# A change to a kernel

A Trainium2 kernel in raw Bass. Each change is traced through the code before it is run; then its result is given, and at the end why.

## The inputs

From the reference program:

~~~python
D_MODEL = 1024
BATCH = 1
SEQ = 256
DEPTH = 2
CTX_LEN = 256
GRID_W = 64
HG_HEADS = 4
HG_DK = 128
HG_DV = 128
HG_WIDTH = HG_HEADS * HG_DK
POOL_WINDOWS = (2, 4, 8, 16)
POOL_GROUPS = len(POOL_WINDOWS)
POOL_WIDTH = 512
POOL_GD = POOL_WIDTH // POOL_GROUPS
D_FF = 2816
CHUNK = 64
N_MOD = 9
EPS = 1e-6
IN_SIZES = (HG_WIDTH, HG_WIDTH, HG_WIDTH, HG_HEADS * HG_DV, HG_HEADS * HG_DV, POOL_WIDTH, D_MODEL, D_MODEL)
IN_COLS = sum(IN_SIZES)
IN_SPLITS = tuple(int(s) for s in np.cumsum(IN_SIZES)[:-1])
kernel_name = 'hgrn2_pool_macaron_hybrid'
_drawn_inputs = setup_inputs
def setup_inputs(seed: int = 0) -> dict:
    key = jax.random.key(seed)
    ks = jax.random.split(key, 19)
    nrm = lambda k, shape, s: jax.random.normal(k, shape, jnp.float32) * s
    return {
        'x': nrm(ks[0], (BATCH, SEQ, D_MODEL), 1.0),
        'c': nrm(ks[1], (BATCH, D_MODEL), 1.0),
        'ctx': nrm(ks[2], (BATCH, CTX_LEN, D_MODEL), 1.0),
        'c_ctx': nrm(ks[3], (D_MODEL,), 1.0),
        'ada_w': nrm(ks[4], (DEPTH, D_MODEL, N_MOD * D_MODEL), D_MODEL ** -0.5),
        'ada_b': nrm(ks[5], (DEPTH, N_MOD * D_MODEL), 0.02),
        'norm_w': 1.0 + nrm(ks[6], (DEPTH, 3, D_MODEL), 0.02),
        'ffn_wg': nrm(ks[7], (DEPTH, 2, D_MODEL, D_FF), D_MODEL ** -0.5),
        'ffn_wu': nrm(ks[8], (DEPTH, 2, D_MODEL, D_FF), D_MODEL ** -0.5),
        'ffn_wd': nrm(ks[9], (DEPTH, 2, D_FF, D_MODEL), D_FF ** -0.5),
        'w_in': nrm(ks[10], (DEPTH, D_MODEL, IN_COLS), D_MODEL ** -0.5),
        'lower_bounds': nrm(ks[11], (2, DEPTH, HG_WIDTH), 0.5),
        'hg_norm_w': 1.0 + nrm(ks[12], (DEPTH, HG_HEADS * HG_DV), 0.02),
        'pool_w': nrm(ks[13], (DEPTH, POOL_GROUPS, POOL_GD, POOL_GD), POOL_GD ** -0.5),
        'pool_scale': 1.0 + nrm(ks[14], (DEPTH, POOL_WIDTH), 0.02),
        'w_branch_a': nrm(ks[15], (DEPTH, HG_HEADS * HG_DV, D_MODEL), (HG_HEADS * HG_DV) ** -0.5),
        'w_branch_b': nrm(ks[16], (DEPTH, POOL_WIDTH, D_MODEL), POOL_WIDTH ** -0.5),
        'w_out': nrm(ks[17], (DEPTH, D_MODEL, D_MODEL), D_MODEL ** -0.5),
        'final_norm_w': 1.0 + nrm(ks[18], (D_MODEL,), 0.02),
    }
def setup_inputs(seed=0):
    import zlib
    import numpy as np
    out = dict(_drawn_inputs(seed))
    spreads = {}
    factors = {'ctx': 5.795,
     'c_ctx': 4.887,
     'norm_w': 2.801,
     'lower_bounds': 8.0,
     'hg_norm_w': 8.0,
     'pool_scale': 6.244,
     'final_norm_w': 2.903}
    for name, (base, spread) in spreads.items():
        noise = np.random.default_rng([zlib.crc32(name.encode()), seed]).standard_normal(out[name].shape)
        drawn = base * np.exp(spread * noise) if base else spread * noise
        out[name] = __import__('jax').numpy.asarray(drawn.astype(out[name].dtype))
    for name, factor in factors.items():
        out[name] = (out[name] * factor).astype(out[name].dtype)
    return out
~~~

## The kernel

This version passes the check below. Parts that the changes do not touch are left out, as marked.

~~~python
from contextlib import ExitStack
import numpy as np
import concourse.bass as bass
import concourse.mybir as mybir
from concourse.alu_op_type import AluOpType as ALU
ACT = mybir.ActivationFunctionType
F32 = mybir.dt.float32
F32R = mybir.dt.float32r
BF16 = mybir.dt.bfloat16
U8 = mybir.dt.uint8
P = 128
D = 1024
ND = D // P
TOK = 256
ALL = 2 * TOK
NLAYER = 2
NMOD = 9
NF = 2816 // P
PARTS = (8, 8, 6)
NH = 4
# ... lines 21 to 23 left out
EPS = 1e-6
UNIT = 1024
RING = 4
AHEAD = 3
START = 2 * ND
# ... lines 29 to 36 left out
ROW_BANK = (6, 7, 3, 4)
LAST_NORM = 3 * NLAYER - 1
FFN_UNITS = 2 * NF + len(PARTS) * ND
MIX_UNITS = 4 + 4 + 3 * 6 + 6 + 2 * ND + ND
LAYER_UNITS = 2 * FFN_UNITS + MIX_UNITS
LAST_UNITS = 2 * NF + NF
N_UNITS = START + NLAYER * LAYER_UNITS - FFN_UNITS + LAST_UNITS
# ... lines 44 to 64 left out
def program(nc, resid_in, c_in, c_cols_in, cols_in, poolw_in, box_in, masks_in, ident_in, fin_in, weights, adaw, gate_dram, out):
    with ExitStack() as stack:
        sem = lambda name: stack.enter_context(nc.semaphore(name))
# ... lines 68 to 90 left out
        S, T, A, AX, scan_at = [], [], [], [], []
# ... lines 92 to 116 left out
        h_tok, _ = sb("h_tok", [P, 2, D], F32, v_at)
        gate_rows, _ = sb("gate_rows", [P, D], F32, sig_a_at)
        fin_rows, _ = sb("fin_rows", [P, D], F32, sig_a_at + 4096)
        out_tok, _ = sb("out_tok", [P, 2, D], F32, sig_a_at + 8192)
        gated, _ = sb("gated", [P, 2, 512], F32, scan_at[1])
        head_t, _ = sb("head_t", [P, 2, ALL])
        r_cols, _ = sb("r_cols", [P, 2, ALL // P])
# ... lines 124 to 129 left out
        lb_e, _ = sb("lb_e", [P, 4, NLAYER * 2 * NH])
# ... lines 131 to 133 left out
        ident, _ = sb("ident", [P, P])
        ones, _ = sb("ones", [P, P])
        eps_c, _ = sb("eps_c", [P, 1])
# ... lines 137 to 139 left out
        bank = [stack.enter_context(nc.psum_tensor(f"bank{i}", [P, 512], F32)) for i in range(8)]
# ... lines 141 to 144 left out
        s_used = sem("units_multiplied")
# ... lines 146 to 167 left out
        s_diag = sem("diag_ready")
        s_bc = sem("rstd_spread")
# ... lines 170 to 197 left out
        s_phi = sem("p_hi_ready")
        s_plo = sem("p_lo_ready")
        s_sgb = sem("sig_b_out")
        s_mt = sem("merge_a")
        s_mg = sem("branches_merged")
# ... lines 203 to 208 stand in the diff
        s_fh = sem("final_residual")
        s_fsq = sem("final_squares")
        s_fb = sem("final_bias")
        s_fstd = sem("final_std")
        s_frec = sem("final_rstd")
        s_fw = sem("final_weighted")
        s_fin_a = sem("out_rows_scalar")
        s_fin_v = sem("out_rows_vector")
# ... lines 217 to 220 left out
        def streams(ntok):
            return range(ntok // TOK)
        def span(s):
            return slice(s * TOK, (s + 1) * TOK)
        block = stack.enter_context(nc.Block())
        @block.sync
        def _(sp):
# ... lines 228 to 235 left out
            with sp.Fori(START // RING + 1, N_UNITS // RING) as i:
                for j in range(RING):
                    sp.wait_ge(s_used, i * RING + (j - RING + 1))
                    sp.dma_start(raw[:, j, :], weights[bass.ds(i * RING + j, 1)].rearrange("a p n -> (a p) n")
                                 ).then_inc(s_raw[j], 16)
            i = N_UNITS // RING
            for j in range(N_UNITS % RING):
                sp.wait_ge(s_used, i * RING + (j - RING + 1))
                sp.dma_start(raw[:, j, :], weights[i * RING + j]).then_inc(s_raw[j], 16)
            for t in range(2):
                sp.wait_ge(s_fin_v, t + 1)
                sp.dma_start(out[:, t, 512:D], out_tok[:, t, 512:D]).then_inc(s_out, 16)
            sp.wait_ge(s_out, 16 * 4)
        @block.gpsimd
        def _(pool):
            pool.memset(ones[:], 1.0).then_inc(s_const, 1)
            pool.memset(eps_c[:], EPS).then_inc(s_const, 1)
# ... lines 253 to 257 left out
            def load(first, count):
                with pool.Fori(first // 2, (first + count) // 2) as i:
# ... lines 260 to 265 left out
                for s in range(2):
                    pool.dma_start(box[s][:], box_in[s]).then_inc(s_box, 16)
                pool.dma_start(poolw[:], poolw_in[layer]).then_inc(s_box, 16)
            ahead = ADA[(0, "mix")][0] + 6
            load(2, ahead - 2)
# ... lines 271 to 289 stand in the diff
                if unit_wait is not None:
                    pe.wait_ge(s_lo, unit_wait - START)
                for k in range(k0, k1):
                    if chunk_wait is not None:
                        pe.wait_ge(chunk_wait[0], chunk_wait[1] + k + 1)
                    first = k == k0 if start is None else start and k == k0
                    last = k == k1 - 1 if stop is None else stop and k == k1 - 1
                    pe.matmul(ps, w_hi[:, slot, k, :], hi(k), start=first, stop=False)
                    pe.matmul(ps, w_hi[:, slot, k, :], lo(k), start=False, stop=False)
                    mm = pe.matmul(ps, w_lo[:, slot, k, :], hi(k), start=False, stop=last)
                if done:
                    mm.then_inc(s_used, 1)
            def totals(ps, squares, nt):
                for t in range(nt // P):
                    mm = pe.matmul(ps[:, t:t + 1], squares[:, t * P:(t + 1) * P], ones[:, 0:1],
                                   start=True, stop=True)
                return mm
            def start_columns():
                pe.wait_ge(s_load, 32)
                for b in range(START):
                    if b % 4 == 0:
                        pe.wait_ge(s_rows, b // 4 + 1)
                    mm = pe.matmul(bank[0][:, 2 * b:2 * b + 2], start_rows[0:2, b // 4, b % 4 * P:(b % 4 + 1) * P],
                                   ident[0:2, 0:2], start=True, stop=True)
                mm.then_inc(s_cols, 1)
            def keep_busy(n, count):
                if n in (0, LAST_NORM):
# ... lines 317 to 331 stand in the diff
                for s in range(nstream):
                    for t in range(2):
# ... lines 334 to 340 stand in the diff
                        mm = pe.matmul(bank[4 + 2 * s][:, t:t + 1], sq[:, 1, s * TOK + t * P:s * TOK + (t + 1) * P],
                                       ones[:, 0:1], start=False, stop=True, skip_group_check=True)
                    mm.then_inc(s_ssq, 1)
# ... lines 344 to 356 stand in the diff
                at = u_count(n_norm)
                side_by_side = 5 if nt == ALL else 4
                if nt == ALL:
                    pe.wait_ge(s_ufirst, n_norm + 1)
# ... lines 361 to 381 left out
                for g in range(AHEAD):
                    for k in range(side_by_side, ND):
# ... lines 384 to 388 left out
                        mm = pe.matmul(bank[g][:, 0:nt], w_hi[:, g, k, :], u_lo[:, k, 0:nt], start=False,
                                       stop=(k == ND - 1), skip_group_check=True)
                    mm.then_inc(s_used, 1)
            def down_rows(part, n, base, hid):
                if part == 0:
                    pe.wait_ge(s_htok, 4)
                last_part = part == len(PARTS) - 1
                for u in range(n):
                    half_of, j = u // (n // 2), u % (n // 2)
# ... lines 398 to 401 left out
                    for kk, t in cells:
                        f = 2 * j + kk
                        if half_of == 0 and t == 0:
                            pe.wait_ge(s_hid_lo, hid + f + 1)
                        ps = bank[4 + 2 * half_of + t]
                        ts = slice(t * P, (t + 1) * P)
                        wh = view(w_hi, u % RING * UNIT + kk * 512, [1, 512])
                        wl = view(w_lo, u % RING * UNIT + kk * 512, [1, 512])
                        pe.matmul(ps[:], hid_hi[:, f, ts], wh, start=(part == 0 and f == 0), stop=False,
                                  skip_group_check=True)
                        pe.matmul(ps[:], hid_hi[:, f, ts], wl, start=False, stop=False, skip_group_check=True)
                        mm = pe.matmul(ps[:], hid_lo[:, f, ts], wh, start=False, stop=(last_part and f == n - 1),
                                       skip_group_check=True)
                        if last_part and u == n - 1 and t == 0 and kk == 1:
                            mm.then_inc(s_down, 1)
                    mm.then_inc(s_used, 1)
            def ffn(layer, which, n_norm):
# ... lines 419 to 423 left out
                hid, res = hid_count(layer, which), res_count(layer, which)
                def up(i, b):
                    pe.wait_ge(s_up_free, i * 2 + (hid + b + 1))
                    for j in (2 * b, 2 * b + 1):
                        half(bank[j][:, 0:ntok], j, 0, ND, hi, lo, i * 4 + (base + j + 1), done=True)
                for part, n in enumerate(PARTS):
                    if part == 0:
# ... lines 431 to 437 stand in the diff
                        up(i, 1)
                    base += 2 * n
                    if n_norm == LAST_NORM:
                        down_rows(part, n, base, hid)
                        base += n
                        hid += n
                        continue
                    with pe.Fori(0, ND // 4) as i:
                        for j in range(4):
                            pe.wait_ge(s_res, i * 4 + (res + j + 1))
                            half(bank[4 + j][:, 0:ntok], j % RING, 0, n, hh, hl, i * 4 + (base + j + 1),
                                 (s_hid_lo, hid) if j == 0 else None, done=True)
                    base += ND
                    hid += n
                    res += ND
            def scan_step(layer, head, step):
# ... lines 454 to 459 left out
                tiles = range(2 * (ffn_tok(layer, 1) // TOK))
                if step == STEP_STATE:
                    for a in range(2):
                        k0 = TOK + a * P
                        pe.matmul(ps[:, a * TOK:(a + 1) * TOK], Sh[:, 0, k0:k0 + P], Sh[:, 2, 0:TOK],
                                  start=True, stop=False)
                        mm = pe.matmul(ps[:, a * TOK:(a + 1) * TOK], Sh[:, 3, k0:k0 + P], Sh[:, 1, 0:TOK],
                                       start=False, stop=True)
                elif step == STEP_CROSS:
                    for t in tiles:
                        here, there = t * P, (t ^ 1) * P
                        key, query = (0, 2) if t % 2 == 0 else (3, 1)
                        mm = pe.matmul(ps[:, here:here + P], Sh[:, key, here:here + P],
                                       Sh[:, query, there:there + P], start=True, stop=True)
                else:
                    for t in tiles:
                        if step == 0:
                            mm = pe.matmul(ps[:, t * P:(t + 1) * P], Sh[:, 2, t * P:(t + 1) * P],
# ... lines 478 to 480 left out
                        mm = pe.matmul(ps[:, here], mixed[:, step % 2, 0, here], mixed[:, step % 2, 1, here],
                                       start=True, stop=True)
                mm.then_inc(s_score, 1)
            def head_out(layer, head):
# ... lines 485 to 493 left out
                for a in range(2):
                    mm = pe.matmul(o[:, 0:TOK], vh(2 + a), AX[par][:, a, :], start=False, stop=(a == 1))
                if ffn_tok(layer, 1) == ALL:
                    for a in range(2):
                        mm = pe.matmul(o[:, TOK:ALL], vh(2 + a), A[par][:, 1, a * TOK:(a + 1) * TOK],
                                       start=(a == 0), stop=(a == 1))
                mm.then_inc(s_av, 1)
            def head_total(layer, head):
                n = layer * NH + head
                pe.wait_ge(s_hsq, n + 1)
                totals(bank[6], head_t[:, 0, :], ffn_tok(layer, 1)).then_inc(s_hss, 1)
            def head_spread(layer, head):
# ... lines 506 to 508 left out
                pe.matmul(bank[6][:, 0:nt], ones[:], head_t[:, 0, 0:nt], start=True, stop=True).then_inc(s_hbc, 1)
            def natural(banks, unit, j, ntile, half_of=(0, 2), u_wait=None, n_norm=None, bank_wait=None):
# ... lines 511 to 513 left out
                for kk in range(*half_of):
# ... lines 515 to 531 left out
                    for t in range(ntile):
                        ts = slice(t * P, (t + 1) * P)
                        mm = pe.matmul(bank[banks[t]][:], u_lo[:, k, ts], wh, start=False, stop=(k == ND - 1))
                if half_of[1] == 2:
                    mm.then_inc(s_used, 1)
            def mixer(layer, n_norm):
# ... lines 538 to 602 left out
                for g in range(NG):
                    for s in streams(nt):
                        for a in range(2):
                            mm = pe.matmul(bank[g][:, span(s)], pv[:, 2 * s + a, g * P:(g + 1) * P],
                                           box[s][:, a, g, :], start=(a == 0), stop=(a == 1))
                    mm.then_inc(s_dmm, 1)
# ... lines 609 to 645 left out
            for u in range(START):
# ... lines 647 to 649 left out
                for q in range(2):
                    mm = pe.matmul(bank[2 * m + q][0:2, :], c_cols[:, k, :],
                                   start_w[k // 4][:, u % ND, q * 512:(q + 1) * 512],
                                   start=(k == 0), stop=(k == ND - 1))
                mm.then_inc(s_used, 1)
# ... lines 655 to 662 left out
        def _(act):
            tables = [0]
            def split_next(base, i, j):
                act.wait_ge(s_used, i * 4 + (base + j - RING + 1) if i is not None else base + j - RING + 1)
                landed = (base + j - START) // RING + 1
                act.wait_ge(s_raw[j % RING], ((i + landed) if i is not None else landed) * 16)
                act.activation(view(w_hi, (j % RING) * UNIT, [1, UNIT]), raw[:, j % RING, :], ACT.Copy
# ... lines 670 to 684 left out
                        act.wait_ge(s_rlast, n)
                    else:
                        act.wait_ge(s_res, 4 + res + d + 1)
                    act.activation(sq[:, 1, span(s)], h[:, d, span(s)], ACT.Square).then_inc(s_sq, 1)
            def load_sqrt():
# ... lines 690 to 701 stand in the diff
                for d in range(ND):
                    for s in streams(nt):
                        act.wait_ge(s_nt, 2 * ND * n + 2 * d + (s + 1) * 2 * TOK // nt)
                        ins = act.activation(u_hi[:, d, span(s)], norm_t[:, d % 4, span(s)], ACT.Identity,
                                             bias=shift_c[:, s, d:d + 1])
                        if d == 0 and s == 0 and nt == ALL:
# ... lines 708 to 718 stand in the diff
                if n_norm == 0:
                    act.wait_ge(s_cland, 16)
                    act.activation(silu_c[:], silu_c[:], ACT.Silu).then_inc(s_silu_c, 1)
                base = ffn_base(layer, which)
# ... lines 723 to 742 stand in the diff
                    res = res_count(layer, which) + part * ND
                    if to_norm:
                        load_sqrt()
                        for d in range(ND):
                            split_next(base + d // 4 * 4, None, d % 4 + AHEAD)
                            square(n_norm + 1, d, res)
                    else:
                        with act.Fori(0, rounds) as i:
# ... lines 751 to 753 left out
            def proj(layer, head, which, ps, nt):
# ... lines 755 to 761 left out
                else:
                    act.activation(T[par][:, which - 1, :], ps[:], ACT.Sigmoid).then_inc(s_proj, 1)
                    act.activation(S[par][:, 0 if which == 1 else 3, :], ps[:], ACT.Sigmoid, scale=-1.0
                                   ).then_inc(s_proj, 1)
            def mix_directions(n, step, nt):
# ... lines 767 to 769 left out
                for m, (array, other) in enumerate(((0, 3), (1, 2))):
                    ins = act.activation(view(mixed, (step % 2 * 2 + m) * ALL, [2 * hb, nt // (2 * hb)], [hb, 2], [1, hb]),
                                         view(S[n % 2], array * ALL, [2 * hb, nt // (2 * hb)],
                                              [(other - array) * ALL + hb, 2], [1, hb]), ACT.Copy)
                ins.then_inc(s_mix, 1)
            def head_std(n, nt):
                act.wait_ge(s_hss, n + 1)
                act.activation(r_cols[:, 1, 0:nt // P], bank[6][:, 0:nt // P], ACT.Sqrt, bias=eps_c[:],
                               scale=1.0 / P).then_inc(s_hstd, 1)
            def head_hi(layer, head, nt):
                act.wait_ge(s_at, layer * NH + head + 1)
                act.activation(a_hi[:, head, 0:nt], head_t[:, 1, 0:nt], ACT.Copy).then_inc(s_ahi, 1)
            def mixer(layer, n_norm):
# ... lines 783 to 785 left out
                for j in range(4):
                    if j == 3:
                        split_next(base, None, j + AHEAD)
                        act.wait_ge(s_used, base + 4)
# ... lines 790 to 795 left out
                for j in range(4):
                    split_next(base, None, j + AHEAD)
                    act.wait_ge(s_used, base + j + 1)
                    proj(layer, 0, j, bank[4 + j], nt if j in (0, 3) else ALL)
                base += 4
                for head in range(NH):
                    n = layer * NH + head
                    par = head % 2
                    for piece in range(12):
# ... lines 805 to 809 left out
                        if piece % 2:
                            act.wait_ge(s_used, base + j + 1)
# ... lines 812 to 831 left out
                        elif piece == NSTEP:
# ... lines 833 to 835 left out
                            act.activation(head_t[:, 0, 0:nt], bank[7][:, 0:nt], ACT.Square).then_inc(s_hsq, 1)
# ... lines 837 to 842 left out
                def gate_b(ps, b, unit_used):
                    act.wait_ge(s_used, unit_used)
# ... lines 845 to 848 left out
                for g in range(NG):
                    act.wait_ge(s_dmm, layer * NG + g + 1)
                    act.activation(dpool[:, g, 0:nt], bank[g][:, 0:nt], ACT.Copy).then_inc(s_dout, 1)
# ... lines 852 to 869 left out
                with act.Fori(0, ND // 2 - 1) as i:
# ... lines 871 to 877 left out
                load_sqrt()
                for d in range(ND):
                    split_next(base + d // 4 * 4, None, d % 4 + AHEAD)
                    square(n_norm + 1, d, res_count(layer, 0) + len(PARTS) * ND)
            act.dma_start(cols[:], cols_in).then_inc(s_load, 16)
            act.dma_start(ident[:], ident_in).then_inc(s_load, 16)
# ... lines 884 to 886 left out
            act.activation(lb_e[:, 1, :], lb_e[:, 0, :], ACT.Exp).then_inc(s_silu_c, 1)
# ... lines 888 to 897 left out
            def scaled_rows(t):
                act.wait_ge(s_fw, t + 1)
                act.wait_ge(s_frec, t + 1)
                act.activation(out_tok[:, t, 0:512], out_tok[:, t, 0:512], ACT.Copy, scale=r_cols[:, 1, 2 + t:3 + t]
# ... lines 902 to 919 stand in the diff
        def _(dve):
            chain = [0]
            def link(ins):
                chain[0] += 1
                ins.then_inc(s_chain, 1)
                dve.wait_ge(s_chain, chain[0])
            def split_lo(base, i, j):
                dve.wait_ge(s_hi, i * 4 + (base + j + 1 - START) if i is not None else base + j + 1 - START)
                dve.tensor_tensor(view(w_lo, (j % RING) * UNIT, [1, UNIT]), raw[:, j % RING, :],
                                  view(w_hi, (j % RING) * UNIT, [1, UNIT]).bitcast(F32), ALU.subtract
                                  ).then_inc(s_lo, 1)
            def ada_pair(pair, first, cells=range(2)):
                for j in cells:
                    dve.wait_ge(s_aland[j], (pair + first // 2 + 1) * 16)
                    for s in range(2):
                        dve.wait_ge(s_ada, pair * 4 + (2 * (first + j) + s + 1))
                        dve.scalar_tensor_tensor(
                            out=junk[:, s, :], in0=ada_raw[:, j, :], scalar=1.0, in1=silu_c[:, s, :],
                            op0=ALU.mult, op1=ALU.mult,
                            accum_out=mod[:, s, bass.ds(pair * 2 + (START + first + j), 1)]).then_inc(s_ada, 1)
# ... lines 940 to 944 left out
            def norm_columns(layer, k0, norm_i):
                if layer or k0:
                    dve.wait_ge(s_ada, 2 + 2 * ((layer * NMOD + k0 + 2) * ND - START))
                link(dve.tensor_tensor(scale_c[:], mod_of(layer, k0 + 1), column(cols, k0 + 1, layer), ALU.add))
                link(dve.scalar_tensor_tensor(out=scale_c[:], in0=scale_c[:], scalar=1.0,
                                              in1=view(cols, C_NORM + (layer * 3 + norm_i) * ND, [0, 2], [1, ND]),
                                              op0=ALU.add, op1=ALU.mult))
                link(dve.tensor_tensor(shift_c[:], mod_of(layer, k0), column(cols, k0, layer), ALU.add))
            def gate_columns(layer, k, factor):
                dve.wait_ge(s_ada, 2 + 2 * ((layer * NMOD + k + 1) * ND - START))
                link(dve.tensor_tensor(gate_c[:], mod_of(layer, k), column(cols, k, layer), ALU.add))
                link(dve.tensor_scalar(gate_c[:], gate_c[:], factor, None, ALU.mult))
            def spread(std, into, offset, nt):
# ... lines 958 to 962 left out
            def add_squares(n, d):
# ... lines 964 to 969 left out
                dve.tensor_tensor(sq_sum[:, 0:nt], sq_sum[:, 0:nt], sq[:, d % 2, 0:nt], ALU.add).then_inc(s_sqs, 1)
            def norm(n):
                nt = norm_tok(n)
                for s in streams(nt):
                    dve.wait_ge(s_std, stream_count(n) + s + 1)
                    spread(r_cols[:, 0, 2 * s:2 * s + 2], diag, s * TOK, TOK).then_inc(s_diag, 1)
                if n == 0:
                    dve.wait_ge(s_cols, 1)
                    link(dve.tensor_copy(mod[:, :, 0:START], view(bank[0], 0, [1, 2], [2, START])))
                    norm_columns(0, 0, 0)
                    for j in range(AHEAD):
                        split_lo(START, None, j)
                def scaled(d):
                    for s in streams(nt):
                        if d == 0:
                            dve.wait_ge(s_bc, stream_count(n) + s + 1)
                        dve.scalar_tensor_tensor(out=norm_t[:, d % 4, span(s)], in0=h[:, d, span(s)],
                                                       scalar=scale_c[:, s, d:d + 1], in1=bank[5 + 2 * s][:, 0:TOK],
                                                       op0=ALU.mult, op1=ALU.mult).then_inc(s_nt, 2 * TOK // nt)
                def low(d):
                    dve.wait_ge(s_uhi, u_count(n) + d + 1)
                    for s in streams(nt):
                        ins = dve.scalar_tensor_tensor(out=u_lo[:, d, span(s)], in0=norm_t[:, d % 4, span(s)],
                                                       scalar=shift_c[:, s, d:d + 1],
                                                       in1=u_hi[:, d, span(s)].bitcast(F32),
                                                       op0=ALU.add, op1=ALU.subtract)
# ... lines 996 to 1001 left out
            def residual(d, ps, nt, last=False):
                for s in streams(nt):
                    hd = h[:, bass.ds(d, 1), span(s)].rearrange("p a n -> p (a n)")
                    ins = dve.scalar_tensor_tensor(
                        out=hd, in0=ps[:, span(s)],
                        scalar=gate_c[:, s, bass.ds(d, 1)], in1=hd, op0=ALU.mult, op1=ALU.add)
# ... lines 1008 to 1013 stand in the diff
                norm(n_norm)
                if n_norm == 0:
                    dve.wait_ge(s_silu_c, 3)
                    dve.wait_ge(s_mland, 16)
                    link(dve.tensor_copy(masks[:], masks_f[:]))
                base = ffn_base(layer, which)
                hid = hid_count(layer, which)
                last_ffn = layer == NLAYER - 1 and which == 1
                ada_at = ADA.get((layer, f"ffn{which}"), (None, 0))[0]
                for part, n in enumerate(PARTS):
                    with dve.Fori(0, n // 2) as i:
                        for b in range(2):
                            split_lo(base, i, 2 * b + AHEAD)
                            dve.wait_ge(s_silu, i * 2 + (hid + b + 1))
                            dve.tensor_tensor(hid_t[:, b, 0:nt], silu_t[:, b, 0:nt], bank[2 * b + 1][:, 0:nt],
                                              ALU.mult).then_inc(s_up_free, 1)
                            dve.wait_ge(s_hid_hi, i * 2 + (hid + b + 1))
# ... lines 1031 to 1035 left out
                            split_lo(base, i, 2 * b + AHEAD + 1)
                        if ada_at is not None:
                            ada_pair(i, ada_at)
                    base += 2 * n
                    hid += n
                    if ada_at is not None:
# ... lines 1042 to 1049 stand in the diff
                                split_lo(base, i, j + AHEAD)
                        base += n
                        continue
                    if part == 0:
                        gate_columns(layer, k0 + 2, 0.5)
                    rounds = ND // 4
                    to_norm = part == len(PARTS) - 1
                    if to_norm:
# ... lines 1058 to 1061 left out
                        for d in range(ND):
                            dve.wait_ge(s_used, base + d + 1)
                            residual(d, bank[4 + d % 4], nt, d == ND - 1)
                            split_lo(base + d // 4 * 4, None, d % 4 + AHEAD)
                            add_squares(n_norm + 1, d)
                    else:
                        with dve.Fori(0, rounds) as i:
                            for j in range(4):
                                dve.wait_ge(s_used, i * 4 + (base + j + 1))
                                residual(i * 4 + j, bank[4 + j], nt)
                                split_lo(base, i, j + AHEAD)
# ... lines 1073 to 1077 left out
            def prepare_head(layer, head):
# ... lines 1079 to 1083 left out
                for d in range(2):
                    dve.tensor_scalar(T[par][:, d, :], T[par][:, d, :], one_of(d), lb_of(d), ALU.mult, ALU.add)
# ... lines 1086 to 1091 left out
            def prepare_step(n, step):
                Sh, Th = S[n % 2], T[n % 2]
                nt = ffn_tok(n // NH, 1)
                if step == 1:
                    link(dve.tensor_tensor(Sh[:, 2, 0:nt], Sh[:, 1, 0:nt], Th[:, 0, 0:nt], ALU.mult))
                    dve.tensor_tensor(Sh[:, 1, 0:nt], Sh[:, 1, 0:nt], Th[:, 1, 0:nt], ALU.mult).then_inc(s_prep, 1)
# ... lines 1098 to 1121 left out
            def head_diag(n, nt):
                dve.wait_ge(s_hstd, n + 1)
                spread(r_cols[:, 1, 0:nt // P], head_t, 0, nt).then_inc(s_hdg, 1)
# ... lines 1125 to 1132 left out
            def merge(layer, head, step):
# ... lines 1134 to 1137 left out
                if step == 0:
                    dve.tensor_tensor(dst, src, view(ident, 0, [0, ns], [0, 2], [1, P]), ALU.mult).then_inc(s_merge, 1)
# ... lines 1140 to 1142 left out
            def mixer(layer, n_norm):
# ... lines 1144 to 1198 left out
                dve.wait_ge(s_used, base)
# ... lines 1200 to 1220 left out
                def merge_branches(i, b, at):
                    dve.wait_ge(s_used, i * 4 + (base + at + 1))
# ... lines 1223 to 1225 left out
                    dve.tensor_tensor(mix_t[:, b, 1, 0:nt], sig_b[:, b, 0:nt], bank[4 * b + 2][:, 0:nt],
                                      ALU.mult).then_inc(s_mt, 1)
                    dve.wait_ge(s_mt, i * 2 + (layer * ND + b + 1))
                    dve.tensor_tensor(sa, mix_t[:, b, 0, 0:nt], mix_t[:, b, 1, 0:nt], ALU.add).then_inc(s_mg, 1)
# ... lines 1230 to 1252 left out
                if layer == NLAYER - 1:
                    dve.wait_ge(s_ada, 2 + 2 * ((layer * NMOD + NMOD) * ND - START))
                    at0 = (layer * NMOD + NMOD - 1) * ND
                    link(dve.tensor_tensor(lb_e[:, 0, 0:ND], mod[:, 0, at0:at0 + ND],
                                           cols[:, C_ADAB + at0:C_ADAB + at0 + ND], ALU.add))
                    dve.tensor_scalar(lb_e[:, 0, 0:ND], lb_e[:, 0, 0:ND], 0.5, None, ALU.mult).then_inc(s_gf, 1)
                for d in range(ND):
                    dve.wait_ge(s_used, base + d + 1)
                    residual(d, bank[OUT_BANK[d % 4]], nt, d == ND - 1)
                    split_lo(base + d // 4 * 4, None, d % 4 + AHEAD)
# ... lines 1263 to 1271 left out
            cell = lambda t, l: view(lb_e, t * NLAYER * 2 * NH + l * NH, [NLAYER * NH, 2], [1, NH])
            one = lambda t: view(lb_e, t * NLAYER * 2 * NH, [NH, 2], [1, NH])
            link(dve.tensor_tensor(one(2), low(0), low(1), ALU.max))
            for l in range(NLAYER):
                link(dve.tensor_tensor(cell(0, l), low(l), one(2), ALU.subtract))
            dve.wait_ge(s_silu_c, 2)
            link(dve.tensor_tensor(one(3), cell(1, 0), cell(1, 1), ALU.add))
            link(dve.reciprocal(one(3), one(3)))
            for l in range(NLAYER):
                link(dve.tensor_tensor(cell(0, l), cell(1, l), one(3), ALU.mult))
            link(dve.tensor_tensor(lb[:, :, 0, :], cell(0, 0), cell(0, 0), ALU.subtract))
            link(dve.tensor_tensor(lb[:, :, 1, :], cell(0, 0), cell(0, 1), ALU.add))
            link(dve.tensor_tensor(lb[:, :, 1, :], lb[:, :, 1, :], cell(0, 0), ALU.subtract))
            link(dve.tensor_scalar(one_lb[:], lb[:], -1.0, 1.0, ALU.mult, ALU.add))
            for d in range(ND):
                add_squares(0, d)
            for b in range(4):
                dve.wait_ge(s_used, START - 1 + b // 2)
                dve.tensor_copy(start_rows[0:2, b, :], bank[b][0:2, :]).then_inc(s_rows, 1)
            n_norm = 0
            for layer in range(NLAYER):
                ffn(layer, 0, n_norm)
# ... lines 1294 to 1328 stand in the diff
    return (2 * layer + which) * NF
def res_count(layer, which):
    return layer * (2 * len(PARTS) + 1) * ND + which * (len(PARTS) + 1) * ND
def norm_res(n):
    return res_count(n // 3, 0) + (0, len(PARTS) * ND, (len(PARTS) + 1) * ND)[n % 3]
# ... lines 1334 to 1337 left out
def norm_tok(n):
    return ALL if n < 3 * NLAYER - 1 else TOK
def u_count(n):
    return ND * (n + n // 3 + (n % 3 == 2))
def kernel(x, c, ctx, c_ctx, ada_w, ada_b, norm_w, ffn_wg, ffn_wu, ffn_wd, w_in, lower_bounds,
# ... lines 1343 to 1354 left out
    def ffn_units(l, n):
        units, f0 = [], 0
        gate, up = columns(wg[l, n]), columns(wu[l, n])
        for size in PARTS:
# ... lines 1359 to 1423 left out
    args.append(nc.dram_tensor("gate_dram", (ND, P), F32).ap())
# ... lines 1425 to 1428 left out
~~~

## The check

Each version is built for the chip and then run in the instruction-level simulator with its race detector on. The run must end, and the outputs must be finite and agree with the reference within bounds. A version can fail by a data race, a semaphore race, a deadlock, NaN or inf, wrong values, a read of memory that it has not written, or a refusal by the build. The simulator fills memory that was never written with NaN and refuses most reads of bytes that still belong to an earlier tile. The race detector takes semaphore waits and drains, with what follows from them, as order. Queue order serves between TensorE's matmuls and transposes, except in the row-tile case below; on another engine it does not order a compute instruction's write after an earlier compute instruction's read, whatever the distance. It also counts as data races, when nothing orders them, two engines on one PSUM bank and 32-partition quadrant, reads included; two matmuls from different row tiles of one tiling mode into one bank and quadrant; and two Pool instructions in which different Q7 cores both read or both write the same 16 partitions, the cores being counted from each operand's start partition. A wait on an engine's compute instruction covers its earlier compute instructions. Most reads of SBUF or PSUM bytes last written under another tensor's name are refused, padding included.

## Change 1, to the kernel above

~~~diff
--- before.py
+++ after.py
@@ -203,6 +203,7 @@
         s_tr = sem("residual_transposed")
         s_htok = sem("residual_rows_out")
         s_gf = sem("last_gate_ready")
+        s_grow = sem("last_gate_row_out")
         s_gd = sem("last_gate_stored")
         s_frows = sem("last_rows_landed")
         s_down = sem("first_tile_done")
@@ -271,19 +272,13 @@
             mixer_tables(0)
             load(ahead, N_ADA - ahead)
             mixer_tables(1)
-            pool.wait_ge(s_gf, 1)
-            pool.dma_start(gate_dram.rearrange("d p -> p d"), lb_e[:, 0, 0:ND], allow_slow_non_contiguous=True).then_inc(s_gd, 16)
+            pool.wait_ge(s_grow, 1)
+            pool.dma_start(gate_dram[:, :], head_t[0:ND, 0, 0:P]).then_inc(s_gd, 16)
             pool.wait_ge(s_gd, 16)
             pool.wait_ge(s_used, ffn_base(NLAYER - 1, 1))
             pool.dma_start(gate_rows[:], gate_dram.rearrange("d p -> (d p)").partition_broadcast(P)
                            ).then_inc(s_frows, 16)
             pool.dma_start(fin_rows[:], fin_in.partition_broadcast(P)).then_inc(s_frows, 16)
-            pool.wait_ge(s_frows, 32)
-            for n in range(3):
-                pool.wait_ge(s_fh, n + 1)
-                at_n = slice(512 * (n // 2), 512 * (n // 2) + 512)
-                pool.tensor_tensor(out_tok[:, n % 2, at_n], h_tok[:, n % 2, at_n], fin_rows[:, at_n], ALU.mult
-                                   ).then_inc(s_fw, 1)
         @block.tensor
         def _(pe):
             def half(ps, slot, k0, k1, hi, lo, unit_wait, chunk_wait=None, done=False, start=None, stop=None):
@@ -317,15 +312,20 @@
                     return
                 for _ in range(count):
                     pe.matmul(bank[3][:, 0:P], ones[:], ident[:], start=True, stop=True)
-            def residual_rows(n, group):
+            def residual_rows(n, first, last):
                 if n != LAST_NORM:
                     return
-                for b in group:
-                    t, half_of = ROW_BANK.index(b) % 2, ROW_BANK.index(b) // 2
-                    for d in range(4):
-                        mm = pe.matmul(bank[b][:, d * P:(d + 1) * P], h[:, 4 * half_of + d, t * P:(t + 1) * P], ident[:],
-                                       start=True, stop=True)
-                    mm.then_inc(s_tr, 1)
+                if first == 0:
+                    pe.wait_ge(s_gf, 1)
+                    pe.matmul(bank[0][0:ND, 0:P], lb_e[:, 0, 0:ND], ident[:], start=True, stop=True
+                              ).then_inc(s_tr, 1)
+                for m in range(first, last):
+                    b, d = ROW_BANK[m // 4], m % 4
+                    t, half_of = m // 4 % 2, m // 8
+                    mm = pe.matmul(bank[b][:, d * P:(d + 1) * P], h[:, 4 * half_of + d, t * P:(t + 1) * P], ident[:],
+                                   start=True, stop=True)
+                    if d == 3:
+                        mm.then_inc(s_tr, 1)
             def norm_total(n):
                 nstream = norm_tok(n) // TOK
                 pe.wait_ge(s_sqs, (ND - 2) * (n + 1))
@@ -334,7 +334,7 @@
                         pe.matmul(bank[4 + 2 * s][:, t:t + 1], sq_sum[:, s * TOK + t * P:s * TOK + (t + 1) * P],
                                   ones[:, 0:1], start=(t == 0), stop=False, skip_group_check=True)
                 keep_busy(n, KEEP_BUSY[0])
-                residual_rows(n, (6,))
+                residual_rows(n, 0, 5)
                 for s in range(nstream):
                     pe.wait_ge(s_sq, sq_count(n) + ND + s)
                     for t in range(2):
@@ -344,13 +344,13 @@
                 if n == 0:
                     start_columns()
                 keep_busy(n, KEEP_BUSY[1])
-                residual_rows(n, (7,))
+                residual_rows(n, 5, 9)
                 for s in range(nstream):
                     pe.wait_ge(s_diag, stream_count(n) + s + 1)
                     pe.matmul(bank[5 + 2 * s][:, 0:TOK], ones[:], view(diag, s * TOK, [1, TOK]), start=True, stop=True
                               ).then_inc(s_bc, 1)
                 keep_busy(n, KEEP_BUSY[2])
-                residual_rows(n, (3, 4))
+                residual_rows(n, 9, 16)
             def abreast(nt, unit, n_norm):
                 for g in range(AHEAD):
                     pe.wait_ge(s_lo, unit - START + g)
@@ -431,7 +431,7 @@
                         pe.wait_ge(s_up_free, hid + 2)
                         abreast(ntok, base + 1, n_norm)
                         if n_norm == LAST_NORM:
-                            pe.wait_ge(s_htok, 1)
+                            pe.wait_ge(s_htok, 3)
                         half(bank[3][:, 0:ntok], 3, 0, ND, hi, lo, base + 4, done=True)
                     with pe.Fori(int(part == 0), n // 2) as i:
                         up(i, 0)
@@ -690,12 +690,21 @@
                 tables[0] += 1
                 act.activation(sqrt_junk[:], eps_c[:], ACT.Sqrt).then_inc(s_table, 1)
                 act.wait_ge(s_table, tables[0])
+            def rows_out(n):
+                act.wait_ge(s_tr, n + 2)
+                act.activation(h_tok[:, n % 2, 512 * (n // 2):512 * (n // 2) + 512], bank[ROW_BANK[n]][:], ACT.Copy
+                               ).then_inc(s_htok, 1)
             def norm(n):
                 nt = norm_tok(n)
                 for s in streams(nt):
                     act.wait_ge(s_ssq, stream_count(n) + s + 1)
                     act.activation(r_cols[:, 0, 2 * s:2 * s + 2], bank[4 + 2 * s][:, 0:2], ACT.Sqrt, bias=eps_c[:],
                                    scale=1.0 / D).then_inc(s_std, 1)
+                if n == LAST_NORM:
+                    act.wait_ge(s_tr, 1)
+                    act.activation(head_t[0:ND, 0, 0:P], bank[0][0:ND, 0:P], ACT.Copy).then_inc(s_grow, 1)
+                    rows_out(0)
+                    rows_out(1)
                 if n == 0:
                     for j in range(AHEAD):
                         split_next(START, None, j)
@@ -708,11 +717,7 @@
                             ins.then_inc(s_ufirst, 1)
                     ins.then_inc(s_uhi, 1)
                 if n == LAST_NORM:
-                    for b in (3, 6, 7, 4):
-                        t, half_of = ROW_BANK.index(b) % 2, ROW_BANK.index(b) // 2
-                        act.wait_ge(s_tr, ROW_BANK.index(b) + 1)
-                        act.activation(h_tok[:, t, 512 * half_of:512 * half_of + 512], bank[b][:], ACT.Copy
-                                       ).then_inc(s_htok, 1)
+                    rows_out(2)
             def ffn(layer, which, n_norm):
                 nt = ffn_tok(layer, which)
                 norm(n_norm)
@@ -723,20 +728,28 @@
                 hid = hid_count(layer, which)
                 last_ffn = layer == NLAYER - 1 and which == 1
                 for part, n in enumerate(PARTS):
-                    with act.Fori(0, n // 2) as i:
+                    def pair(i, base=base, hid=hid):
                         for b in range(2):
                             split_next(base, i, 2 * b + AHEAD)
+                            if last_ffn and part == 0 and b == 0 and isinstance(i, int):
+                                rows_out(3)
                             act.wait_ge(s_used, i * 4 + (base + 2 * b + 2))
                             act.activation(silu_t[:, b, 0:nt], bank[2 * b][:, 0:nt], ACT.Silu).then_inc(s_silu, 1)
                             act.wait_ge(s_up_free, i * 2 + (hid + b + 3))
                             act.activation(hid_hi[:, bass.ds(i * 2 + b, 1), 0:nt].rearrange("p a n -> p (a n)"),
                                            hid_t[:, b, 0:nt], ACT.Copy).then_inc(s_hid_hi, 1)
                             split_next(base, i, 2 * b + AHEAD + 1)
+                    peeled = int(last_ffn and part == 0)
+                    if peeled:
+                        pair(0)
+                    with act.Fori(peeled, n // 2) as i:
+                        pair(i)
                     base += 2 * n
                     hid += n
                     rounds = ND // 4
                     to_norm = part == len(PARTS) - 1
                     if last_ffn and to_norm:
+                        load_sqrt()
                         for j in range(n - AHEAD):
                             split_next(base, None, j + AHEAD)
                         return
@@ -902,18 +915,20 @@
                                ).then_inc(s_fin_a, 1)
                 act.wait_ge(s_fin_a, t + 1)
                 act.dma_start(out[:, t, 0:512], out_tok[:, t, 0:512]).then_inc(s_out, 16)
-            load_sqrt()
             for n in range(4):
                 t, half_of = n % 2, n // 2
                 act.wait_ge(s_fh, n + 1)
                 act.activation(junk[:, t, 512 * half_of:512 * half_of + 512],
                                h_tok[:, t, 512 * half_of:512 * half_of + 512], ACT.Square,
                                accum_out=r_cols[:, 0, n:n + 1]).then_inc(s_fsq, 1)
+                act.wait_ge(s_fsq, n + 1)
                 if half_of:
-                    act.wait_ge(s_fsq, n + 1)
                     act.wait_ge(s_fb, t + 1)
                     act.activation(r_cols[:, 1, 2 + t:3 + t], r_cols[:, 0, n:n + 1], ACT.Sqrt,
                                    bias=r_cols[:, 1, t:t + 1], scale=1.0 / D).then_inc(s_fstd, 1)
+                else:
+                    act.activation(r_cols[:, 1, t:t + 1], r_cols[:, 0, n:n + 1], ACT.Identity, bias=eps_c[:],
+                                   scale=1.0 / D).then_inc(s_fb, 1)
             for t in range(2):
                 scaled_rows(t)
         @block.vector
@@ -1008,6 +1023,11 @@
                     if last and s == 0 and nt == ALL:
                         ins.then_inc(s_rlast, 1)
                 ins.then_inc(s_res, 1)
+            def final_residual(n):
+                t, half_of = n % 2, n // 2
+                at_n = slice(512 * half_of, 512 * half_of + 512)
+                link(dve.tensor_tensor(gated[:, t, :], bank[4 + n][:], gate_rows[:, at_n], ALU.mult))
+                dve.tensor_tensor(h_tok[:, t, at_n], h_tok[:, t, at_n], gated[:, t, :], ALU.add).then_inc(s_fh, 1)
             def ffn(layer, which, n_norm):
                 nt = ffn_tok(layer, which)
                 k0 = 6 * which
@@ -1042,8 +1062,14 @@
                         ada_at += n
                     if last_ffn:
                         if part == len(PARTS) - 1:
-                            for j in range(n - AHEAD):
-                                split_lo(base, None, j + AHEAD)
+                            split_lo(base, None, AHEAD)
+                            split_lo(base, None, AHEAD + 1)
+                            dve.wait_ge(s_htok, 4)
+                            dve.wait_ge(s_frows, 32)
+                            dve.wait_ge(s_used, base + n // 2)
+                            final_residual(0)
+                            split_lo(base, None, AHEAD + 2)
+                            final_residual(1)
                             return
                         with dve.Fori(0, n // 4) as i:
                             for j in range(4):
@@ -1294,35 +1320,24 @@
                 mixer(layer, n_norm + 1)
                 ffn(layer, 1, n_norm + 2)
                 n_norm += 3
-            def final_residual(n):
-                t, half_of = n % 2, n // 2
-                at_n = slice(512 * half_of, 512 * half_of + 512)
-                link(dve.tensor_tensor(gated[:, t, :], bank[4 + n][:], gate_rows[:, at_n], ALU.mult))
-                dve.tensor_tensor(h_tok[:, t, at_n], h_tok[:, t, at_n], gated[:, t, :], ALU.add).then_inc(s_fh, 1)
-            def reciprocal_and_scale(t):
+            def final_out(t):
                 std = r_cols[:, 1, 2 + t:3 + t]
                 dve.wait_ge(s_fstd, t + 1)
                 dve.reciprocal(std, std).then_inc(s_frec, 1)
                 dve.wait_ge(s_frec, t + 1)
-                dve.wait_ge(s_fw, 3)
-                dve.tensor_scalar(out_tok[:, t, 512:D], out_tok[:, t, 512:D], std, None, ALU.mult).then_inc(s_fin_v, 1)
-            dve.wait_ge(s_htok, 4)
-            dve.wait_ge(s_frows, 32)
-            dve.wait_ge(s_used, N_UNITS - PARTS[-1] // 2)
-            for n in range(2):
-                final_residual(n)
+                dve.scalar_tensor_tensor(out=out_tok[:, t, 512:D], in0=h_tok[:, t, 512:D], scalar=std,
+                                         in1=fin_rows[:, 512:D], op0=ALU.mult, op1=ALU.mult).then_inc(s_fin_v, 1)
+            dve.wait_ge(s_fh, 2)
             for t in range(2):
-                dve.wait_ge(s_fsq, t + 1)
-                dve.tensor_scalar(r_cols[:, 1, t:t + 1], r_cols[:, 0, t:t + 1], 1.0 / D, EPS, ALU.mult, ALU.add
-                                  ).then_inc(s_fb, 1)
+                dve.tensor_tensor(out_tok[:, t, 0:512], h_tok[:, t, 0:512], fin_rows[:, 0:512], ALU.mult
+                                  ).then_inc(s_fw, 1)
             dve.wait_ge(s_down, 1)
             final_residual(2)
             dve.wait_ge(s_used, N_UNITS)
             final_residual(3)
             dve.wait_ge(s_fh, 4)
-            link(dve.tensor_tensor(out_tok[:, 1, 512:D], h_tok[:, 1, 512:D], fin_rows[:, 512:D], ALU.mult))
             for t in range(2):
-                reciprocal_and_scale(t)
+                final_out(t)
 def ffn_tok(layer, which):
     return TOK if layer == NLAYER - 1 and which == 1 else ALL
 def hid_count(layer, which):
~~~

### Trace

1. The hunks, in order:
   - New semaphore `s_grow`.
   - Pool's gate DMA now reads `head_t[0:ND, 0, 0:P]` after `s_grow`. Pool's three products into `out_tok` go away.
   - `residual_rows(n, first, last)` adds a matmul into bank 0 and splits 16 transposes as 0-4, 5-8 and 9-15.
   - PE waits `s_htok` 3 instead of 1 before bank 3.
   - ACT gains `rows_out(n)`. It copies the gate row and rows 0 and 1 before `u_hi`, row 2 after it, and row 3 inside a peeled first `pair`.
   - `load_sqrt` moves ahead of the last splits.
   - ACT computes the final bias in `r_cols[:, 1, t]`.
   - `final_residual` moves up. DVE runs residuals 0 and 1 among the last splits, takes over `s_fw`, and ends with a fused `final_out`.

2. Gate row values. `lhsT` is `lb_e[:, 0, 0:ND]` (128 x 8) and the moving operand is `ident` (128 x 128), so bank 0 gets out[d, p] = lb_e[p, d] on partitions 0-7. ACT copies it to `head_t[0:8, 0, 0:128]`. The DMA stores it at `gate_dram[d, p]`, which is what the old transposing DMA produced. ACT may read PSUM, PE reads SBUF and the DMA touches only SBUF and DRAM, so every operand is legal.

3. Does anything still use `head_t`? DVE's `spread(..., head_t, ...)` precedes its `s_gf` increment, and PE waits `s_gf` 1. PE's `head_spread` read is an earlier matmul. ACT waits `s_tr` 1, which follows both, so the write is ordered. Pool's read waits `s_grow` 1, and no later write to `head_t` is printed.

4. `s_tr` by hand: the gate matmul makes 1, m=3 makes 2 (bank 6), m=7 makes 3 (bank 7), m=11 makes 4 (bank 3) and m=15 makes 5 (bank 4). `rows_out(n)` waits n+2, giving 2, 3, 4, 5 with `ROW_BANK[n]` = 6, 7, 3, 4. Row 2 has t=0, half 1 and row 3 has t=1, half 1, matching `m // 4 % 2` and `m // 8`. Index and count agree.

5. Are the source rows of `h` complete? The first group reads chunks 0-3, and m=4 only chunk 0. Six square sums have passed by then, so those residuals are done. m=8 reads chunk 4 and later ones reach chunk 7, all after the `s_sq` wait, which needs the last square and hence the last residual. Complete.

6. Bank reuse in `norm_total`. At LAST_NORM only stream 0 runs, so totals use bank 4 and the spread uses bank 5. m=12..15 overwrite bank 4 after `s_diag`; that follows `s_std`, so ACT's read of the totals is over. m=8 enters bank 3 after `s_sq`. The other question is m=4 in bank 7, and the gate row in bank 0, before `s_sq`: DVE may still be in `residual(7, bank[OUT_BANK[3]])`. `OUT_BANK` is in left-out lines. The earlier ALL-token norm after a mixer writes banks 4 and 6 at this point, which points away from those two but does not settle 0 or 7. This remains an unseen constant, and no printed line shows a conflict.

7. Bank 0 afterwards. ACT's copy precedes its `u_hi` activations. PE's `abreast` in bank 0 multiplies `u_hi`, whose readiness comes from ACT's `s_uhi`; that wait covers the earlier copy. The exact wait is in the left-out lines 361-381, but the operand requires it.

8. Banks 3 and 4 afterwards. The `half` into bank 3 waits `s_htok` 3, and the third copy is bank 3. `down_rows` part 0 waits `s_htok` 4 before bank 4, and the fourth copy is bank 4. Banks 6 and 7 are covered too.

9. Can the moved copies deadlock? PE issues m=5..7 before it waits `s_diag`. ACT issues `s_std` before its waits on `s_tr`. Copy 2 needs m=11, after `s_diag`, which DVE gives from `s_std`. Copy 3 sits in `pair(0)` after a split whose slot is already used, and `s_tr` 5 needs nothing from that pair. `s_gf` is raised in the mixer before the residuals. No cycle.

10. Peeling. `pair(0)` gives `i * 4 = 0` and `bass.ds(b, 1)` with integers, as `residual(d, ...)` does. `Fori(1, 4)` then covers i = 1, 2, 3, so all eight tiles are done once. Other FFNs keep `Fori(0, n // 2)`, with an `i` for which the isinstance test is meant to be false. `part` is read while current.

11. `h_tok` shares `v_at`. Its first write now waits `s_tr` 2, after all PE reads of V in program order; the Trainium skill says MATMULs start and complete in program order. Each part is rewritten as `h_tok` before DVE reads it past `s_htok` 4.

12. Last down part, n=6. Splits 3 and 4 come first, then DVE waits `s_used` base+3, meaning units 0-2, whose weights are already split. Banks 4 and 5 are finished and PE goes on to 6 and 7, with units 3 and 4 available. Split 5 comes between the residuals; ACT produced its high part after `s_used` base+2. PE at unit 5 waits for that split, while DVE waits for nothing from unit 5 there. `s_frows` 32 needs Pool's DMAs, whose `s_used` target is the start of this FFN. No cycle, and the base+3 value equals the old N_UNITS - 3.

13. DVE hazards without Pool. `final_residual(2)` rewrites `gated[:, 0, :]`, read by residual 0's add; `dve.wait_ge(s_fh, 2)` stands between. Residual 3 on slot 1 is covered as well. The half-0 products read `h_tok` after the same wait and `fin_rows` after `s_frows` 32. `final_out` follows `s_fh` 4 and `s_frec` t+1, and writes columns 512:D, disjoint from ACT's 0:512. ACT waits `s_fw` t+1, now raised by DVE alone up to 2. Sync waits `s_fin_v` as before.

14. Final statistics. For n=0,1 ACT sums into `r_cols[:, 0, n]`, waits `s_fsq` n+1, then forms sum/D + eps in `r_cols[:, 1, n]`. For n=2,3 it waits `s_fb` t+1 and takes sqrt(sum/D + that), the correct RMS. DVE's earlier reads of `r_cols` precede its `s_fh`, so these writes are ordered. `s_fb` now has only ACT as its raiser.

15. Table order. The moved `load_sqrt` follows the last Silu; Copy, Square and Identity are cheap, and the Trainium skill says copy and identity appear in every set, so Sqrt stays valid.

16. Weighing. Counts, values, aliases and waits close. The riskiest new access is m=4's early write of bank 7, beside the bank 0 gate row. The `s_sqs` wait closes both unless the last residual uses one of those banks, which no printed line shows. The forecast is a pass, with a PSUM conflict as the main alternative.

Verdict before the run: it passes the check (chance of passing: 77 in 100).

### Result

The version passed the check. It also gave the right result on a Trainium2 chip.

## Why change 1 passed

A near version failed with a data race:

~~~text
PsumBankConflict: PSUM bank conflict (core 0): PE WRITE(bank5) and the earlier Activation READ(bank5) both use PSUM bank 5, partitions 0-31, and nothing orders them: the earlier instruction is Activation instruction #885 and engine PE is only synchronized with Activation instructions through #884.
Prior Instruction I-9008 : ACT Activation wait:S[residual_transposed]>=1 out=[dt.float32@head_t_95_set:[[1024, 8], [1, 128]]] in=[dt.float32@bank5_set+256:[[512, 8], [1, 128]], 0, 1, 0] func=ActivationFunctionType.Copy  update:S[last_gate_row_out]++1
[cut]
~~~

From that version to this one:

~~~diff
--- before.py
+++ after.py
@@ -318,5 +318,5 @@
                 if first == 0:
                     pe.wait_ge(s_gf, 1)
-                    pe.matmul(bank[5][0:ND, TOK:TOK + P], lb_e[:, 0, 0:ND], ident[:], start=True, stop=True
+                    pe.matmul(bank[0][0:ND, 0:P], lb_e[:, 0, 0:ND], ident[:], start=True, stop=True
                               ).then_inc(s_tr, 1)
                 for m in range(first, last):
@@ -703,5 +703,5 @@
                 if n == LAST_NORM:
                     act.wait_ge(s_tr, 1)
-                    act.activation(head_t[0:ND, 0, 0:P], bank[5][0:ND, TOK:TOK + P], ACT.Copy).then_inc(s_grow, 1)
+                    act.activation(head_t[0:ND, 0, 0:P], bank[0][0:ND, 0:P], ACT.Copy).then_inc(s_grow, 1)
                     rows_out(0)
                     rows_out(1)
~~~

The riskiest point is the reuse of the bank that carries the gate row. PE writes `bank[0][0:ND, 0:P]`, and ACT copies it into `head_t` only after `s_std` has been raised.

The next printed PE write to bank 0 is in `abreast`. Its printed matmul reads `u_lo`, which DVE's `low` forms only after it waits `s_uhi`; its matmuls on `u_hi` are among left-out lines. ACT produces `u_hi` after that copy in `norm`, so a wait on it also covers the copy. By the check's stated rule, a wait on an engine's compute instruction covers its earlier compute instructions. The exact wait is among left-out lines; the pass supports it.

The near version put the row in `bank[5][0:ND, TOK:TOK + P]`. PE's next write there is the spread, `pe.matmul(bank[5 + 2 * s][:, 0:TOK], ...)`, held by `s_diag`. DVE raises `s_diag` after ACT's `s_std`, and ACT issues `s_std` before the gate copy.

PE therefore knew ACT only through #884, likely that Sqrt. The copy, #885 (I-9008), was unordered with the PE write to bank 5. The columns differ, but the check works by bank and 32-partition quadrant. The PSUM page states the same rule for the chip. Bank 0 takes the row away from the spread.

The trace in hindsight. The forecast was right. Step 7 decided it: ACT's copy precedes its `u_hi` activations, and `abreast` needs `u_hi` before it rewrites bank 0. Step 7 rests on a left-out wait. Step 6 rests on the unseen `OUT_BANK`: whether the last residual could still read bank 0 or 7 as the gate row and m=4 are written. The simulator pass settles that doubt for the check, since its detector found no such conflict. Step 16 ranked that early write as riskiest. The near run shows the later side, ACT's read against PE's next write, which step 7 had treated.

To carry over. When a small result is parked in a PSUM bank between two stages, find the next writer of that bank, and check that a wait before it covers the reader's copy, as a wait on that copy or on a later compute instruction of the same engine does, directly or through another engine, and one that reaches only an earlier instruction of that engine does not. Disjoint columns do not help within one bank and quadrant.
